# A change to a kernel

A Trainium2 kernel in Tile for eight cores. Each change is traced through the code before it is run; then its result is given, and at the end why.

## The inputs

From the reference program:

~~~python
D_MODEL = 1024
BATCH = 1
SEQ = 1024
DEPTH = 1
EPS = 1e-5
D_SSD = D_MODEL
SSD_HEAD_DIM = 64
SSD_HEADS = D_SSD // SSD_HEAD_DIM
SSD_GROUPS = 2
SSD_HEADS_PER_GROUP = SSD_HEADS // SSD_GROUPS
SSD_STATE = 128
CONV_WIDTH = 4
CHUNK = 128
D_XBC = D_SSD + 2 * SSD_GROUPS * SSD_STATE
D_ATTN = D_MODEL
ATTN_HEADS = 8
ATTN_QK_DIM = 64
ATTN_V_DIM = D_ATTN // ATTN_HEADS
D_QK = ATTN_HEADS * 2 * ATTN_QK_DIM
Q_BLOCK = 128
D_MIX = D_SSD + D_ATTN
SPLITS = [D_SSD,
          D_SSD + D_XBC,
          D_SSD + D_XBC + SSD_HEADS,
          D_SSD + D_XBC + SSD_HEADS + D_QK,
          D_SSD + D_XBC + SSD_HEADS + 2 * D_QK,
          D_SSD + D_XBC + SSD_HEADS + 2 * D_QK + D_ATTN]
D_IN_PROJ = SPLITS[-1] + D_ATTN
kernel_name = 'hybrid_ssd_diffattn_block'
_drawn_inputs = setup_float32
def setup_float32(seed: int = 0) -> dict:
    key = jax.random.key(0)
    ks = jax.random.split(key, 18)
    f32 = jnp.float32
    x = jax.random.normal(ks[0], (BATCH, SEQ, D_MODEL), f32)
    norm_gain = 1.0 + 0.02 * jax.random.normal(ks[1], (DEPTH, D_MODEL), f32)
    w_in = jax.random.normal(ks[2], (DEPTH, D_MODEL, D_IN_PROJ), f32) * D_MODEL ** -0.5
    conv_w = jax.random.normal(ks[3], (DEPTH, CONV_WIDTH, D_XBC), f32) * CONV_WIDTH ** -0.5
    conv_b = 0.02 * jax.random.normal(ks[4], (DEPTH, D_XBC), f32)
    u = jax.random.uniform(ks[5], (DEPTH, SSD_HEADS), f32)
    dt0 = jnp.exp(u * (math.log(0.1) - math.log(0.001)) + math.log(0.001))
    dt_bias = dt0 + jnp.log(-jnp.expm1(-dt0))
    a_log = jnp.log(jax.random.uniform(ks[6], (DEPTH, SSD_HEADS), f32, 1.0, 16.0))
    d_skip = 1.0 + 0.1 * jax.random.normal(ks[7], (DEPTH, SSD_HEADS), f32)
    ssd_norm_gain = 1.0 + 0.02 * jax.random.normal(ks[8], (DEPTH, D_SSD), f32)
    lambda_q1 = 0.1 * jax.random.normal(ks[9], (DEPTH, ATTN_QK_DIM), f32)
    lambda_k1 = 0.1 * jax.random.normal(ks[10], (DEPTH, ATTN_QK_DIM), f32)
    lambda_q2 = 0.1 * jax.random.normal(ks[11], (DEPTH, ATTN_QK_DIM), f32)
    lambda_k2 = 0.1 * jax.random.normal(ks[12], (DEPTH, ATTN_QK_DIM), f32)
    subln_gain = 1.0 + 0.02 * jax.random.normal(ks[13], (DEPTH, ATTN_V_DIM), f32)
    w_out = jax.random.normal(ks[14], (DEPTH, D_MIX, D_MODEL), f32) * D_MIX ** -0.5
    final_norm_gain = 1.0 + 0.02 * jax.random.normal(ks[15], (D_MODEL,), f32)
    return {'x': x, 'norm_gain': norm_gain, 'w_in': w_in, 'conv_w': conv_w,
            'conv_b': conv_b, 'dt_bias': dt_bias, 'a_log': a_log, 'd_skip': d_skip,
            'ssd_norm_gain': ssd_norm_gain, 'lambda_q1': lambda_q1,
            'lambda_k1': lambda_k1, 'lambda_q2': lambda_q2, 'lambda_k2': lambda_k2,
            'subln_gain': subln_gain, 'w_out': w_out, 'final_norm_gain': final_norm_gain}
def setup_float32(seed=0):
    import zlib
    import numpy as np
    out = dict(_drawn_inputs(seed))
    spreads = {}
    factors = {'conv_b': 3.783,
     'ssd_norm_gain': 21.381,
     'lambda_q1': 35.295,
     'lambda_k1': 51.372,
     'lambda_k2': 29.048,
     'subln_gain': 39.536,
     'final_norm_gain': 8.181,
     'lambda_q2': 8.0}
    for name, (base, spread) in spreads.items():
        noise = np.random.default_rng([zlib.crc32(name.encode()), seed]).standard_normal(out[name].shape)
        drawn = base * np.exp(spread * noise) if base else spread * noise
        out[name] = __import__('jax').numpy.asarray(drawn.astype(out[name].dtype))
    for name, factor in factors.items():
        out[name] = (out[name] * factor).astype(out[name].dtype)
    return out
def setup_inputs():
    return {k: jnp.asarray(v).astype(jnp.bfloat16) for k, v in setup_float32(0).items()}
~~~

## The kernel

This version passes the check below. Parts that the changes do not touch are left out, as marked.

~~~python
import ml_dtypes
import numpy as np
import concourse.bass as bass
from concourse import mybir
F32 = mybir.dt.float32
BF16 = mybir.dt.bfloat16
ALU = mybir.AluOpType
ACTF = mybir.ActivationFunctionType
PE = mybir.EngineType.PE
DVE = mybir.EngineType.DVE
ACT = mybir.EngineType.Activation
POOL = mybir.EngineType.Pool
NOSYNC = mybir.DependencyInfo(mybir.DependencyClass.NoSync, mybir.DependencyReason.DATA)
SYNC = mybir.DependencyInfo(mybir.DependencyClass.Sync, mybir.DependencyReason.DATA)
SHARD8 = ("core_a", "core_b", "hbm")
EPS = 1e-5
LAMBDA_INIT = 0.2
P = 128
HALF = 512
NEG = -1.0e30
OSC = 2.0 ** -8
OMAX = 1.6e18
OOVF = 3.4028235e38 * OSC * OSC
def input_shard_spec():
    return {
        "dt_bias": (None, SHARD8),
        "a_log": (None, SHARD8),
        "d_skip": (None, SHARD8),
    }
ORDER = """
# ... lines 31 to 38 left out
def _tables():
    i = np.arange(P)
    ident = np.eye(P, dtype=np.float32)
    triu = (i[:, None] <= i[None, :]).astype(np.float32)
    pat64 = (i[:, None] % 64 == i[None, :] % 64).astype(np.float32) / 1024.0
    pat32 = (i[:, None] % 32 == i[None, :] % 32).astype(np.float32) / 1024.0
    small = np.concatenate([ident, triu], axis=1).astype(ml_dtypes.bfloat16)
    pats = np.concatenate([pat64, pat32], axis=1)
    bias = (8.0 * 2.0 ** -(np.arange(8) + 1.0)).astype(np.float32)[:, None]
    mask = np.ones((8, 6), np.float32)
    mask[0, 0:3] = 0.0
    return small, pats, bias, mask
def kernel(tc, ins, outs):
    nc = tc.nc
# ... lines 53 to 58 left out
    mask_t = nc.inline_tensor(mask_np, name="tbl_mask")
    pid = nc.partition_id()
    from contextlib import ExitStack
    with ExitStack() as es:
        const = es.enter_context(tc.sbuf_pool(name="const", bufs=1))
        work = es.enter_context(tc.sbuf_pool(name="work", bufs=2))
        psA = es.enter_context(tc.psum_pool(name="psA", bufs=2))
        psD = es.enter_context(tc.psum_pool(name="psD", bufs=2))
        psS = es.enter_context(tc.psum_pool(name="psS", bufs=2))
        psW = es.enter_context(tc.psum_pool(name="psW", bufs=2))
        es.enter_context(tc.manual_schedule(engines={PE, DVE, ACT, POOL, mybir.EngineType.SP}))
        def act(out_, in_, func, **kw):
            return nc.scalar.activation(out_, in_, func, **kw)
        def gated(inst, after):
            tc.add_manual_dep(inst.ins, after.ins.name, SYNC, reason="bandwidth order")
            return inst
        def chain(prev, cur):
            return cur
        def bc(ap, shape):
            return ap.to_broadcast(shape)
        def silu_tanh(out_, z, t):
            nc.vector.scalar_tensor_tensor(out_, t, 1.0, z, ALU.add, ALU.mult)
        wsec = {}
        def wtile(name, n):
            t = const.tile([P, 8, n], BF16, name=f"w_{name}")
            wsec[name] = t
            return t
        def wload(eng, dst, off, k0=0, k1=8):
            return eng.dma_start(out=dst, in_=w_in[0, k0 * P:k1 * P, off].rearrange("(k p) n -> p k n", p=P))
        w_bc = wtile("bc", 512)
        w4 = const.tile([P, 4, 8, 128], BF16, name="w4")
        w_q, w_k, w_xs, w_zs = (w4[:, i, :, :] for i in range(4))
        wn = wtile("n", 258)
        kT = [const.tile([P, HALF], BF16, name=f"kT{i}") for i in range(2)]
        vN = [const.tile([P, 4, P], BF16, name=f"vN{i}") for i in range(2)]
        snd_bc = const.tile([P, 8, 2, 2, 64], BF16, name="snd_bc")
        rcv_bc = const.tile([P, 2, 2, 8, 64], BF16, name="rcv_bc")
        rcv_s = [const.tile([P, 8, 64], BF16, name=f"rcv_s{i}") for i in range(2)]
        snd_s = [const.tile([P, 8, 64], BF16, name=f"snd_s{i}") for i in range(2)]
        PIECES = [(0, 64), (512, 32), (768, 32)]
        snd_a = [const.tile([P, 8, n], BF16, name=f"snd_a{i}") for i, (_, n) in enumerate(PIECES)]
        rcv_a = [const.tile([P, 8, n], BF16, name=f"rcv_a{i}") for i, (_, n) in enumerate(PIECES)]
        snd_o = [const.tile([P, n * 8], BF16, name=f"snd_o{i}") for i, (_, n) in enumerate(PIECES)]
        rcv_o = [w_bc] + [w4[:, 2 * i:2 * i + 2, :, :].rearrange("p a k n -> p (a k n)").rearrange("p (r f) -> p r f", r=8) for i in range(2)]
        st = const.tile([P, 2, P], F32, name="st")
        stb = const.tile([P, 9, P], BF16, name="stb")
        xT = [const.tile([P, 8, 8, 64], BF16, name=f"xT{i}") for i in range(2)]
        xsR = [const.tile([P, 3 + HALF], BF16, name=f"xsR{i}") for i in range(2)]
        D = [dict() for _ in range(2)]
# ... lines 108 to 110 left out
        def exchange(dst, src, **kw):
            s = cc.sems[sem_i[0]]
            sem_i[0] += 1
            inc = cc.remote_dma_broadcast_einops(dst, src, remote_sem=s, **kw)
            return lambda: cc.wait_inc(s, inc, acquire=[dst])
        xo = const.tile([P, 1024], BF16, name="xo")
        xh = const.tile([P, 1024], BF16, name="xh")
        ngrow = const.tile([8, P], BF16, name="ngrow")
        grow = const.tile([9, P], BF16, name="grow")
        cwr = const.tile([4, 640], BF16, name="cwr")
        hmask = const.tile([P, 1], F32, name="hmask")
        small = const.tile([P, 256], BF16, name="small")
        patsT = const.tile([P, 256], F32, name="patsT")
        cb_row = const.tile([P, 5, 128], BF16, name="cb_row")
        conv_w, conv_b = ins["conv_w"], ins["conv_b"]
        ident, triu = small[:, 0:128], small[:, 128:256]
        ones = const.tile([P, 1], BF16, name="ones")
        mhalf = const.tile([P, 8], F32, name="mhalf")
        nc.vector.memset(mhalf[:], -0.5)
        warm = const.tile([P, 1], F32, name="warm")
        act(warm[:], mhalf[:, 0:1], ACTF.Tanh)
        nc.vector.memset(cb_row[:], 0.0)
        nc.vector.memset(ones[:], 1.0)
        nc.sync.dma_start(out=xo[0:64, :], in_=x[0, bass.ds(pid * 64, 64), :])
        nc.scalar.dma_start(out=xo[64:128, :], in_=x[0, bass.ds(pid * 64 + HALF, 64), :])
        nc.sync.dma_start(out=small[:], in_=small_t[:, :])
        nc.scalar.dma_start(out=ngrow[:], in_=ins["norm_gain"][0, :].rearrange("(k p) -> k p", p=P))
        nc.scalar.dma_start(out=cwr[:, 128:640], in_=conv_w[0, :, 1024:1536])
        nc.scalar.dma_start(out=cb_row[0:1, 1:5, :].rearrange("o b p -> o (b p)"), in_=conv_b[0:1, 1024:1536])
        nc.gpsimd.dma_start(out=xh[0:3, :], in_=x[0, bass.ds((pid * 64 + 1021) % 1024, 3), :])
        nc.gpsimd.dma_start(out=xh[3:6, :], in_=x[0, bass.ds(pid * 64 + 509, 3), :])
        nc.gpsimd.dma_start(out=hmask[0:6, :], in_=mask_t[bass.ds(pid, 1), :].rearrange("a p -> p a"))
        slope = const.tile([P, 1], F32, name="slope")
        nc.gpsimd.dma_start(out=slope[:], in_=bias_t[bass.ds(pid, 1), 0].partition_broadcast(P))
        nc.gpsimd.dma_start(out=cwr[:, 0:128], in_=conv_w[0, :, bass.ds(pid * 128, 128)])
        nc.gpsimd.dma_start(out=cb_row[0:1, 0, :], in_=conv_b[0:1, bass.ds(pid * 128, 128)])
        nc.gpsimd.dma_start(out=grow[0:8, :], in_=ins["ssd_norm_gain"][0, :].rearrange("(k p) -> k p", p=P))
        nc.gpsimd.dma_start(out=grow[8:9, :], in_=ins["subln_gain"][0:1, :])
        for k0 in (0, 4):
            wload(nc.sync, w_bc[:, k0:k0 + 4, :], slice(2048, 2560), k0, k0 + 4)
        wload(nc.sync, w_q, bass.ds(pid * 128 + 2576, 128))
        dtb = const.tile([P, 2], BF16, name="dtb")
        alog = const.tile([P, 2], BF16, name="alog")
        dsk = const.tile([P, 1], BF16, name="dsk")
        lamv = const.tile([P, 4, 64], BF16, name="lamv")
# ... lines 156 to 159 left out
        for i, nm in enumerate(("lambda_q1", "lambda_k1", "lambda_q2", "lambda_k2")):
            nc.sync.dma_start(out=lamv[:, i, :], in_=ins[nm][0, :].partition_broadcast(P))
        nc.gpsimd.memset(st[:, 0, :], 0.0)
        nc.gpsimd.memset(stb[:, 0, :], 0.0)
        nc.gpsimd.memset(xsR[0][:, 0:3], 0.0)
        pats = {64: patsT[:, 0:128], 32: patsT[:, 128:256]}
        cols = const.tile([P, 52], F32, name="cols")
        diag = const.tile([P, 5, 4, P], BF16, name="diag")
        def build_diag(blocks):
            for b in blocks:
                for t in range(4):
                    c = 32 + 4 * b + t
                    nc.vector.tensor_scalar(diag[:, b, t, :], ident, cols[:, c:c + 1], 0.5, ALU.mult, ALU.mult)
        dtbf = const.tile([P, 2], F32, name="dtbf")
        dskf = const.tile([P, 1], F32, name="dskf")
        aneg = const.tile([P, 2], F32, name="aneg")
        lprod = const.tile([P, 2, 64], F32, name="lprod")
        lsum = const.tile([P, 2], F32, name="lsum")
        lneg = const.tile([P, 1], F32, name="lneg")
        lexp = const.tile([P, 2], F32, name="lexp")
        sgh = const.tile([P, 8], F32, name="sgh")
        ag4 = const.tile([P, 1], F32, name="ag4")
        def small_consts():
            nc.vector.tensor_copy(dtbf[:], dtb[:])
            nc.vector.tensor_copy(dskf[:], dsk[:])
            act(aneg[:], alog[:], ACTF.Exp)
            nc.vector.tensor_scalar(aneg[:], aneg[:], -1.0, None, ALU.mult)
            for i in range(2):
                nc.vector.tensor_tensor_reduce(lprod[:, i, :], lamv[:, 2 * i, :], lamv[:, 2 * i + 1, :], 1.0, 0.0, ALU.mult, ALU.add, lsum[:, i:i + 1])
            act(lexp[:], lsum[:], ACTF.Exp)
            nc.vector.scalar_tensor_tensor(lneg[:], lexp[:, 1:2], -LAMBDA_INIT, lexp[:, 0:1], ALU.add, ALU.subtract)
            nc.vector.tensor_scalar(lneg[:], lneg[:], OSC, None, ALU.mult)
            nc.vector.tensor_scalar(sgh[:], cols[:, 8:16], 0.5, None, ALU.mult)
            nc.vector.tensor_scalar(ag4[:], cols[:, 16:17], 0.5 * (1.0 - LAMBDA_INIT), None, ALU.mult)
        wo = const.tile([P, 16, 1024], BF16, name="wo")
        ss = work.tile([P, 2], F32, name="ss")
        junk = wo[:, 0, :]
        act(junk[:, 0:512], xo[:, 0:512], ACTF.Square, accum_out=ss[:, 0:1])
        nc.vector.tensor_tensor_reduce(junk[:, 512:1024], xo[:, 512:1024], xo[:, 512:1024], 1.0, 1024 * EPS, ALU.mult, ALU.add, ss[:, 1:2])
        ms = work.tile([P, 1], F32, name="ms")
        nc.vector.tensor_scalar(ms[:], ss[:, 0:1], ss[:, 1:2], 1.0 / 1024, ALU.add, ALU.mult)
        rs = work.tile([P, 1], F32, name="rs")
        nc.gpsimd.tensor_tensor(rs[:], ms[:], mhalf[:, 0:1], ALU.pow)
        hss_ = work.tile([P, 1], F32, name="hss_")
        junk2 = wo[:, 1, :]
        act(junk2[0:6, :], xh[0:6, :], ACTF.Square, accum_out=hss_[0:6, :])
        nc.vector.tensor_scalar(xo[:], xo[:], rs[:], None, ALU.mult)
        hms = work.tile([P, 1], F32, name="ms")
        nc.vector.tensor_scalar(hms[0:6, :], hss_[0:6, :], 1.0 / 1024, EPS, ALU.mult, ALU.add)
        hrs = work.tile([P, 1], F32, name="rs")
        nc.gpsimd.tensor_tensor(hrs[0:6, :], hms[0:6, :], mhalf[0:6, 0:1], ALU.pow)
        prow = psD.tile([P, 8], BF16, name="pd")
        nc.tensor.transpose(prow[:], ngrow[:], ident[0:8, 0:8])
        nc.vector.tensor_copy(cols[:, 0:8], prow[:])
        xoT = const.tile([P, 8, 2, 67], BF16, name="xoT")
        pt = psA.tile([P, 8, 2, 64], BF16, name="ps")
        for k in range(8):
            nc.tensor.transpose(pt[:, k, :, :].rearrange("p h t -> p (h t)"), xo[:, k * P:(k + 1) * P], ident)
        ng_b = cols[:, 0:8].unsqueeze(2)
        gate0 = nc.vector.tensor_tensor(xoT[:, :, 0, 3:67], pt[:, :, 0, :], bc(ng_b, [P, 8, 64]), ALU.mult)
        wait_x0 = exchange(xT[0][:], xoT[:, :, 0, 3:67], repeat="R p k t -> S p k R t")
        nc.vector.tensor_scalar(xh[0:6, :], xh[0:6, :], hrs[0:6, :], hmask[0:6, :], ALU.mult, ALU.mult)
        nc.vector.tensor_tensor(xoT[:, :, 1, 3:67], pt[:, :, 1, :], bc(ng_b, [P, 8, 64]), ALU.mult)
        ph = psA.tile([P, 8, 2, 3], BF16, name="ps")
        for k in range(8):
            nc.tensor.transpose(ph[:, k, :, :].rearrange("p h t -> p (h t)"), xh[0:6, k * P:(k + 1) * P], ident[0:6, 0:6])
        for h in range(2):
            nc.vector.tensor_tensor(xoT[:, :, h, 0:3], ph[:, :, h, :], bc(ng_b, [P, 8, 3]), ALU.mult)
        biasT = const.tile([P, 1024], F32, name="biasT")
        nc.gpsimd.iota(biasT[:], [[1, 1024]], base=-896, channel_multiplier=-1, allow_small_or_imprecise_dtypes=True)
        nc.gpsimd.tensor_scalar(biasT[:], biasT[:], slope[:], 1.0, ALU.mult, ALU.mult)
        nc.gpsimd.affine_select(biasT[:], biasT[:], [[-1, 1024]], ALU.is_ge, NEG, base=896, channel_multiplier=1)
        gated(wload(nc.sync, w_k, bass.ds(pid * 128 + 3600, 128)), gate0)
        wload(nc.sync, wn[:, :, 0:128], bass.ds(pid * 128 + 4624, 128))
        wload(nc.sync, wn[:, :, 128:256], bass.ds(pid * 128 + 5648, 128))
        wload(nc.sync, wn[:, :, 256:258], bass.ds(pid * 2 + 2560, 2))
        wload(nc.sync, w_xs, bass.ds(pid * 128 + 1024, 128))
        wload(nc.sync, w_zs, bass.ds(pid * 128, 128))
        prow2 = psD.tile([P, 44], BF16, name="pd")
        for b in range(5):
            nc.tensor.transpose(prow2[:, 24 + 4 * b - 0:28 + 4 * b], cwr[:, b * P:(b + 1) * P], ident[0:4, 0:4])
        nc.tensor.transpose(prow2[:, 0:9], grow[:], ident[0:9, 0:9])
        nc.vector.tensor_copy(cols[:, 32:52], prow2[:, 24:44])
        nc.vector.tensor_copy(cols[:, 8:17], prow2[:, 0:9])
        build_diag((1, 2, 3, 4))
        nc.vector.tensor_scalar(cb_row[:], cb_row[:], 0.5, None, ALU.mult)
        raw = work.tile([P, 4, 2, 67], BF16, name="bcraw", bufs=1)
        for bp in range(2):
            pr = psA.tile([P, 2, 2, 67], F32, name="ps")
            prev = None
            for b in range(2):
                bb = 2 * bp + b
                for k in range(8):
                    prev = chain(prev, nc.tensor.matmul(pr[:, b, :, :], w_bc[:, k, bb * P:(bb + 1) * P], xoT[:, k, :, :], start=(k == 0), stop=(k == 7)))
            if bp == 0:
                act(raw[:, 0:2, :, :], pr[:], ACTF.Copy)
            else:
                nc.vector.tensor_copy(raw[:, 2:4, :, :], pr[:])
        pc = psA.tile([P, 4, 2, 64], F32, name="ps")
        prev = None
        for b in range(4):
            for t in range(4):
                prev = chain(prev, nc.tensor.matmul(pc[:, b, :, :], diag[:, 1 + b, t, :], raw[:, b, :, t:t + 64], start=(t == 0), stop=False))
            prev = chain(prev, nc.tensor.matmul(pc[:, b, :, :], cb_row[:, 1 + b, :], bc(ones[:], [P, 128]), start=False, stop=True))
        e = work.tile([P, 512], F32, name="xse")
        pcf = pc[:].rearrange("p b h t -> p (b h t)")
        act(e[:], pcf, ACTF.Tanh)
        sv = work.tile([P, 512], BF16, name="bcs", bufs=1)
        silu_tanh(sv[:], pcf, e[:])
# ... lines 269 to 273 left out
        wait_x0()
        wait_bc()
        wait_x1()
        build_diag((0,))
        small_consts()
        xres = [const.tile([P, n * 8], BF16, name=f"xres{i}") for i, (_, n) in enumerate(PIECES)]
        gfs = {n: const.tile([P, n * 8], BF16, name=f"gf{n}") for n in (64, 32)}
        def late_loads():
            for q4 in range(4):
                gated(nc.sync.dma_start(out=wo[:, q4 * 4:(q4 + 1) * 4, :], in_=w_out[0, q4 * 512:(q4 + 1) * 512, :].rearrange("(r p) d -> p r d", p=P)), D[0]["v_done"])
            for (t0, n), t in zip(PIECES, xres):
                f = n * 8
                for j in range(P // n):
                    nc.sync.dma_start(out=t[j * n:(j + 1) * n, :], in_=x[0, bass.ds(pid * n + t0, n), j * f:(j + 1) * f])
            for n, t in gfs.items():
                f = n * 8
                for j in range(P // n):
                    nc.sync.dma_start(out=t[j * n:(j + 1) * n, :], in_=ins["final_norm_gain"][j * f:(j + 1) * f].partition_broadcast(n))
            nc.sync.dma_start(out=patsT[:], in_=pats_t[:, :])
        def proj_T(hf, w):
            pq = psA.tile([P, HALF], F32, name="ps")
            for k in range(8):
                nc.tensor.matmul(pq[:], w[:, k, :], xT[hf][:, k, :, :], start=(k == 0), stop=(k == 7))
            return pq
        def stage_proj(hf):
# ... lines 299 to 301 left out
            d["qT"] = work.tile([P, HALF], BF16, name="qT")
            act(d["qT"][:], pq[:], ACTF.Copy)
            yield
            pk = proj_T(hf, w_k)
# ... lines 306 to 308 left out
            d["sza"] = work.tile([P, 4, P], BF16, name="sza")
            n = 258 if hf == 0 else 256
            for b in range(4):
                pn = psA.tile([P, n], F32, name="ps")
# ... lines 313 to 316 left out
                e = work.tile([P, P], F32, name="zae")
# ... lines 318 to 322 left out
        dtr = const.tile([P, 8, 2], F32, name="dtr")
        def stage_dt():
            pn = psD.tile([P, 4, 2], F32, name="pd")
# ... lines 326 to 330 left out
            ab = work.tile([P, 16], F32, name="ab", bufs=1)
            dtrf = dtr[:].rearrange("p c h -> p (c h)")
            nc.vector.scalar_tensor_tensor(ab[:], dtrf, -1.0, dtrf, ALU.mult, ALU.max)
            act(ab[:], ab[:], ACTF.Exp, scale=-1.0)
            act(ab[:], ab[:], ACTF.Ln, bias=1.0)
            dt = work.tile([P, 16], F32, name="dt", bufs=1)
            nc.vector.scalar_tensor_tensor(dt[:], dtrf, 0.0, ab[:], ALU.max, ALU.add)
            adt = work.tile([P, 8, 2], F32, name="adt", bufs=1)
            nc.vector.tensor_tensor(adt[:], dt[:].rearrange("p (c h) -> p c h", h=2), aneg[:].unsqueeze(1).to_broadcast([P, 8, 2]), ALU.mult)
            hi = work.tile([P, 16], BF16, name="adth", bufs=1)
            adtf = adt[:].rearrange("p c h -> p (c h)")
            nc.vector.tensor_copy(hi[:], adtf)
            lo = work.tile([P, 16], BF16, name="adtl", bufs=1)
# ... lines 344 to 347 left out
        def stage_xz(hf):
            d = D[hf]
            px = proj_T(hf, w_xs)
            yield
            act(xsR[hf][:, 3:3 + HALF], px[:], ACTF.Copy)
            if hf == 0:
                nc.vector.tensor_copy(xsR[1][:, 0:3], xsR[0][:, HALF:HALF + 3])
            yield
            pz = proj_T(hf, w_zs)
            yield
            e2 = work.tile([P, HALF], F32, name="xse")
            act(e2[:], pz[:], ACTF.Tanh, scale=0.5)
            d["szs"] = work.tile([P, HALF], BF16, name="szs")
            silu_tanh(d["szs"][:], pz[:], e2[:])
            yield
            pc = psA.tile([P, HALF], F32, name="ps")
            for t in range(4):
                nc.tensor.matmul(pc[:], diag[:, 0, t, :], xsR[hf][:, t:t + HALF], start=(t == 0), stop=False)
            nc.tensor.matmul(pc[:], cb_row[:, 0, :], bc(ones[:], [P, HALF]), start=False, stop=True)
            yield
            e = work.tile([P, HALF], F32, name="xse")
            act(e[:], pc[:], ACTF.Tanh)
            d["xs"] = work.tile([P, HALF], BF16, name="xsS")
            silu_tanh(d["xs"][:], pc[:], e[:])
            yield
        def tok_view(t, hf):
            if hf == 0:
                return t[:].rearrange("p s t -> p (s t)")
            return t[:].rearrange("p s (q t) -> p q s t", q=2)
        def stage_ssd(hf):
            d = D[hf]
            BT = rcv_bc[:, 0, hf, :, :].rearrange("p r t -> p (r t)")
            CT = rcv_bc[:, 1, hf, :, :].rearrange("p r t -> p (r t)")
            pa = psD.tile([P, 8], F32, name="pd")
            nc.tensor.matmul(pa[:], triu, d["hi"], start=True, stop=False)
            nc.tensor.matmul(pa[:], triu, d["lo"], start=False, stop=True)
            acs = work.tile([P, 8], F32, name="acs")
            nc.vector.tensor_copy(acs[:], pa[:])
            L = work.tile([P, 2, 4, P], BF16, name="L", bufs=1)
            ecs = work.tile([P, 2, 4, P], BF16, name="ecs", bufs=1)
            fin = work.tile([P, 2, 4, 2], F32, name="fin")
            for h in range(2):
                pb = psD.tile([P, 4, P], F32, name="pd")
                seg = work.tile([P, 4, P], F32, name="seg", bufs=1)
                prev = None
                for c in range(4):
                    prev = chain(prev, nc.tensor.matmul(pb[:, c, :], bc(d["hi"][:, 2 * c + h:2 * c + h + 1], [P, P]), triu, start=True, stop=False))
# ... lines 395 to 406 left out
            fe = work.tile([P, 2, 4, 2], F32, name="fe")
            act(fe[:], fin[:], ACTF.Exp)
            pcb = psD.tile([P, 4, P], F32, name="pd")
# ... lines 410 to 414 left out
            cbm = work.tile([P, 4, P], BF16, name="cbm", bufs=1)
            nc.vector.tensor_tensor(cbm[:], pcb[:], triu.unsqueeze(1).to_broadcast([P, 4, P]), ALU.mult)
            M = work.tile([P, 2, 4, P], BF16, name="M", bufs=1)
# ... lines 418 to 420 left out
            pxb = psD.tile([P, 8, P], BF16, name="pd")
# ... lines 422 to 430 left out
            bn = work.tile([P, 4, P], BF16, name="bn", bufs=1)
            act(bn[:], pbn, ACTF.Copy)
            xdt = work.tile([P, 8, 64], BF16, name="xdt")
            nc.vector.tensor_tensor(xdt[:], pxn, d["dt"].unsqueeze(2).to_broadcast([P, 8, 64]), ALU.mult)
            yield
            xdd = work.tile([P, 8, 64], BF16, name="xdd", bufs=1)
            nc.gpsimd.tensor_tensor(xdd[:], xdt[:], fe[:, 1, :, :].rearrange("p c h -> p (c h)").unsqueeze(2).to_broadcast([P, 8, 64]), ALU.mult)
            yield
            pst = psD.tile([P, 4, P], F32, name="pd")
# ... lines 440 to 450 left out
            py = psD.tile([P, 4, P], F32, name="pd")
            prev = None
            for c in range(4):
                g = hf * 4 + c
                for h in range(2):
                    hs = slice(h * 64, (h + 1) * 64)
                    prev = chain(prev, nc.tensor.matmul(py[hs, c, :], xdt[:, 2 * c + h, :], M[:, h, c, :], start=True, stop=False))
                    prev = chain(prev, nc.tensor.matmul(py[hs, c, :], stb[:, g, hs], d["CTd"][:, h, c * P:(c + 1) * P], start=False, stop=True))
            yield
            t1 = work.tile([P, HALF], BF16, name="yt1", bufs=1)
            nc.vector.scalar_tensor_tensor(t1[:], d["xs"][:], dskf[:], py[:].rearrange("p c l -> p (c l)"), ALU.mult, ALU.add)
            if hf == 0:
                nc.vector.tensor_tensor(tok_view(snd_s[hf], hf), t1[:], d["szs"][:], ALU.mult)
            else:
                q = lambda a: a.rearrange("p (q s t) -> p q s t", q=2, s=8)
                nc.vector.tensor_tensor(tok_view(snd_s[hf], hf), q(t1[:]), q(d["szs"][:]), ALU.mult)
            d["wait_s"] = exchange(rcv_s[hf][:], snd_s[hf][:], rearrange="R p S t -> S p R t")
            yield
        def CTd_of(d):
            if "CTd" not in d:
                d["CTd"] = work.tile([P, 2, HALF], BF16, name="CTd", bufs=1)
            return d["CTd"]
        att_wait = {}
        def attn(i):
            hf, b = divmod(i, 4)
            d = D[hf]
            nk = (i + 1) * P
            sn = work.tile([P, 2, 1024], F32, name="sn", bufs=3)
            nmx = work.tile([P, 2, 2], F32, name="nmx", bufs=4)
            nch = (nk + 511) // 512
            for ch in range(nch):
                k0, k1 = ch * 512, min(nk, ch * 512 + 512)
                pss = []
                for m in range(2):
                    ms_ = slice(m * 64, (m + 1) * 64)
                    ps = psS.tile([P, 512], F32, name="S")
                    nc.tensor.matmul(ps[:, 0:k1 - k0], d["qT"][ms_, b * P:(b + 1) * P], kT[ch][ms_, 0:k1 - k0], start=True, stop=True)
                    pss.append(ps)
                yield
                for m in range(2):
                    init = 3.0e38 if ch == 0 else nmx[:, m, ch - 1:ch]
                    t0 = 896 - i * P + k0
                    nc.vector.tensor_tensor_reduce(sn[:, m, k0:k1], pss[m][:, 0:k1 - k0], biasT[:, t0:t0 + k1 - k0], -0.125, init, ALU.add, ALU.min, nmx[:, m, ch:ch + 1])
                yield
            E = work.tile([P, 2, 1024], BF16, name="E", bufs=3)
            rsum = work.tile([P, 2], F32, name="rsum", bufs=3)
            for m in range(2):
                act(E[:, m, 0:nk], sn[:, m, 0:nk], ACTF.Exp, scale=-1.0, bias=nmx[:, m, nch - 1:nch], accum_out=rsum[:, m:m + 1])
                yield
            rr = work.tile([P, 2], F32, name="rr", bufs=3)
            nc.vector.reciprocal(rr[:], rsum[:])
            dg = work.tile([P, 2, P], BF16, name="dg", bufs=3)
            nc.gpsimd.tensor_scalar(dg[:, 0, :], ident, rr[:, 0:1], OSC, ALU.mult, ALU.mult)
            nc.gpsimd.tensor_scalar(dg[:, 1, :], ident, rr[:, 1:2], lneg[:], ALU.mult, ALU.mult)
            yield
            wT = work.tile([P, 8, P], BF16, name="wT")
            for g0 in range(0, i + 1, 4):
                g1 = min(i + 1, g0 + 4)
                pw = psW.tile([P, 4, P], F32, name="pw")
                for j in range(g0, g1):
                    for m in range(2):
                        nc.tensor.matmul(pw[:, j - g0, :], E[:, m, j * P:(j + 1) * P], dg[:, m, :], start=(m == 0), stop=(m == 1))
                yield
                act(wT[:, g0:g1, :], pw[:, 0:g1 - g0, :], ACTF.Copy)
                yield
            po = psW.tile([P, P], F32, name="pw")
            for j in range(i + 1):
                nc.tensor.matmul(po[:], wT[:, j, :], vN[j // 4][:, j % 4, :], start=(j == 0), stop=(j == i))
            osq = work.tile([P, P], BF16, name="osq")
            oss = work.tile([P, 1], F32, name="oss", bufs=3)
            oc = work.tile([P, P], BF16, name="oc", bufs=3)
            yield
            nc.vector.tensor_scalar(oc[:], po[:], OMAX, -OMAX, ALU.min, ALU.max)
            act(osq[:], oc[:], ACTF.Square, accum_out=oss[:])
            yield
            om = work.tile([P, 1], F32, name="om")
            nc.vector.tensor_scalar(om[:], oss[:], 1.0 / 128, EPS * OSC * OSC, ALU.mult, ALU.add)
            orr = work.tile([P, 1], F32, name="orr")
            nc.gpsimd.tensor_tensor(orr[:], om[:], mhalf[:, 0:1], ALU.pow)
            yield
            om2 = work.tile([P, 1], F32, name="om2")
            nc.vector.scalar_tensor_tensor(om2[:], oss[:], OOVF, orr[:], ALU.is_le, ALU.mult)
            ya = work.tile([P, P], BF16, name="ya")
            nc.vector.scalar_tensor_tensor(ya[:], oc[:], om2[:], d["sza"][:, b, :], ALU.mult, ALU.mult)
            yield
            pt_ = psW.tile([P, P], BF16, name="pw")
            nc.tensor.transpose(pt_[:], ya[:], ident)
            yield
            pc_ = 0 if i < 4 else 1 + (i - 4) // 2
            n = PIECES[pc_][1]
            r = P // n
            o = (i % 4 if i < 4 else i % 2) * r
            nc.vector.tensor_scalar(snd_a[pc_][:, o:o + r, :].rearrange("p s t -> p (s t)"), pt_[:], ag4[:], None, ALU.mult)
            if o + r == 8:
                att_wait[pc_] = exchange(rcv_a[pc_][:], snd_a[pc_][:], rearrange="R p S t -> S p R t")
            yield
        def out_mm(ps_, act_ap, r0, cnt, wbase, n):
            f = n * 8
            for r in range(cnt):
                for j in range(P // n):
                    nc.tensor.matmul(ps_[j * n:(j + 1) * n, 0:f], act_ap[:, r0 + r, :], wo[:, wbase + r, j * f:(j + 1) * f], start=(r == 0), stop=(r == cnt - 1))
        accs = {}
        def prep_s(hf):
            d = D[hf]
            d["wait_s"]()
            t2 = work.tile([P, 8, 64], BF16, name="t2")
            nc.vector.tensor_tensor(t2[:], rcv_s[hf][:], rcv_s[hf][:], ALU.mult)
            rg = work.tile([P, 8, 64], BF16, name="rg")
            nc.gpsimd.tensor_tensor(rg[:], rcv_s[hf][:], bc(sgh[:].unsqueeze(2), [P, 8, 64]), ALU.mult)
            d["t2"], d["rg"] = t2, rg
        def stage_out_s(pi):
# ... lines 562 to 566 left out
            pss = psA.tile([P, 2], F32, name="ps")
# ... lines 568 to 573 left out
            ms_ = work.tile([P, 2], F32, name="sms")
            nc.vector.tensor_scalar(ms_[:], pss[:], 0.25 / 512, EPS, ALU.mult, ALU.add)
            rs_ = work.tile([P, 2], F32, name="srs")
            nc.gpsimd.tensor_tensor(rs_[:], ms_[:], mhalf[:, 0:2], ALU.pow)
            prev_acc = xres[pi]
            for g in range(2):
                po = psA.tile([P, HALF], F32, name="ps")
                out_mm(po, d["rg"][:, :, ts], g * 4, 4, g * 4, n)
                yield
                acc = work.tile([P, HALF], F32, name=f"acc{g}", bufs=1 if g == 0 else 2)
# ... lines 584 to 586 left out
        def stage_out_a(pi):
# ... lines 588 to 590 left out
            po = psA.tile([P, HALF], F32, name="ps")
            out_mm(po, rcv_a[pi], 0, 8, 8, n)
            yield
            h = work.tile([P, HALF], F32, name="xse")
            nc.vector.tensor_tensor(h[:, 0:f], po[:, 0:f], accs[pi][:, 0:f], ALU.add)
            hs_ = work.tile([P, HALF], BF16, name="hsq", bufs=1)
            hss = work.tile([P, 1], F32, name="hss")
            act(hs_[:, 0:f], h[:, 0:f], ACTF.Square, accum_out=hss[:])
            yield
            pm = psA.tile([P, 1], F32, name="ps")
            nc.tensor.matmul(pm[:], pats[n], hss[:], start=True, stop=True)
            yield
            hm = work.tile([P, 1], F32, name="hm")
            nc.vector.tensor_scalar(hm[:], pm[:], EPS, None, ALU.add)
            hr = work.tile([P, 1], F32, name="hr")
# ... lines 606 to 612 left out
        def stage_late():
            late_loads()
            yield
        def stage_dts():
            stage_dt()
            yield
        def stage_prep(hf):
            prep_s(hf)
            yield
        def dense():
            for hf in range(2):
                yield from stage_proj(hf)
                if hf == 0:
                    yield from stage_late()
                yield from stage_xz(hf)
# ... lines 628 to 638 left out
~~~

## The check

Each version is built for the chip and then run in the instruction-level simulator with its race detector on. The run must end, and the outputs must be finite and agree with the reference within bounds. A version can fail by a data race, a semaphore race, a deadlock, NaN or inf, wrong values, a read of memory that it has not written, or a refusal by the build. The simulator fills memory that was never written with NaN and refuses most reads of bytes that still belong to an earlier tile. Tile gives a tile its slot at its first write; tiles of one tag take their slots in the order in which the code first writes them, while other ready work may be reordered; a deadlock over slots is found when the kernel is built. The race detector takes semaphore waits and drains, with what follows from them, as order. Queue order serves between TensorE's matmuls and transposes, except in the row-tile case below; on another engine it does not order a compute instruction's write after an earlier compute instruction's read, whatever the distance. It also counts as data races, when nothing orders them, two engines on one PSUM bank and 32-partition quadrant, reads included; two matmuls from different row tiles of one tiling mode into one bank and quadrant; and two Pool instructions in which different Q7 cores both read or both write the same 16 partitions, the cores being counted from each operand's start partition. A wait on an engine's compute instruction covers its earlier compute instructions. Most reads of SBUF or PSUM bytes last written under another tensor's name are refused, padding included.

## Change 1, to the kernel above

~~~diff
--- before.py
+++ after.py
@@ -1,3 +1,4 @@
+import math
 import ml_dtypes
 import numpy as np
 import concourse.bass as bass
@@ -18,9 +19,10 @@
 P = 128
 HALF = 512
 NEG = -1.0e30
-OSC = 2.0 ** -8
+OSC = 2.0 ** -20
+LN_OSC = -20.0 * math.log(2.0)
 OMAX = 1.6e18
-OOVF = 3.4028235e38 * OSC * OSC
+FMAX = 3.4028235e38
 def input_shard_spec():
     return {
         "dt_bias": (None, SHARD8),
@@ -78,6 +80,7 @@
             return ap.to_broadcast(shape)
         def silu_tanh(out_, z, t):
             nc.vector.scalar_tensor_tensor(out_, t, 1.0, z, ALU.add, ALU.mult)
+        wo = const.tile([P, 16, 1024], BF16, name="wo")
         wsec = {}
         def wtile(name, n):
             t = const.tile([P, 8, n], BF16, name=f"w_{name}")
@@ -113,15 +116,14 @@
             sem_i[0] += 1
             inc = cc.remote_dma_broadcast_einops(dst, src, remote_sem=s, **kw)
             return lambda: cc.wait_inc(s, inc, acquire=[dst])
-        xo = const.tile([P, 1024], BF16, name="xo")
-        xh = const.tile([P, 1024], BF16, name="xh")
+        xo, xh = wo[:, 3, :], wo[:, 2, :]
         ngrow = const.tile([8, P], BF16, name="ngrow")
-        grow = const.tile([9, P], BF16, name="grow")
+        grow = const.tile([10, P], BF16, name="grow")
         cwr = const.tile([4, 640], BF16, name="cwr")
         hmask = const.tile([P, 1], F32, name="hmask")
         small = const.tile([P, 256], BF16, name="small")
         patsT = const.tile([P, 256], F32, name="patsT")
-        cb_row = const.tile([P, 5, 128], BF16, name="cb_row")
+        cb_row = const.tile([P, 4, 128], BF16, name="cb_row")
         conv_w, conv_b = ins["conv_w"], ins["conv_b"]
         ident, triu = small[:, 0:128], small[:, 128:256]
         ones = const.tile([P, 1], BF16, name="ones")
@@ -136,14 +138,14 @@
         nc.sync.dma_start(out=small[:], in_=small_t[:, :])
         nc.scalar.dma_start(out=ngrow[:], in_=ins["norm_gain"][0, :].rearrange("(k p) -> k p", p=P))
         nc.scalar.dma_start(out=cwr[:, 128:640], in_=conv_w[0, :, 1024:1536])
-        nc.scalar.dma_start(out=cb_row[0:1, 1:5, :].rearrange("o b p -> o (b p)"), in_=conv_b[0:1, 1024:1536])
+        nc.scalar.dma_start(out=cb_row[0:1, :, :].rearrange("o b p -> o (b p)"), in_=conv_b[0:1, 1024:1536])
         nc.gpsimd.dma_start(out=xh[0:3, :], in_=x[0, bass.ds((pid * 64 + 1021) % 1024, 3), :])
         nc.gpsimd.dma_start(out=xh[3:6, :], in_=x[0, bass.ds(pid * 64 + 509, 3), :])
         nc.gpsimd.dma_start(out=hmask[0:6, :], in_=mask_t[bass.ds(pid, 1), :].rearrange("a p -> p a"))
         slope = const.tile([P, 1], F32, name="slope")
         nc.gpsimd.dma_start(out=slope[:], in_=bias_t[bass.ds(pid, 1), 0].partition_broadcast(P))
         nc.gpsimd.dma_start(out=cwr[:, 0:128], in_=conv_w[0, :, bass.ds(pid * 128, 128)])
-        nc.gpsimd.dma_start(out=cb_row[0:1, 0, :], in_=conv_b[0:1, bass.ds(pid * 128, 128)])
+        nc.gpsimd.dma_start(out=grow[9:10, :], in_=conv_b[0:1, bass.ds(pid * 128, 128)])
         nc.gpsimd.dma_start(out=grow[0:8, :], in_=ins["ssd_norm_gain"][0, :].rearrange("(k p) -> k p", p=P))
         nc.gpsimd.dma_start(out=grow[8:9, :], in_=ins["subln_gain"][0:1, :])
         for k0 in (0, 4):
@@ -164,11 +166,12 @@
         nc.gpsimd.memset(xsR[0][:, 0:3], 0.0)
         pats = {64: patsT[:, 0:128], 32: patsT[:, 128:256]}
         cols = const.tile([P, 52], F32, name="cols")
-        diag = const.tile([P, 5, 4, P], BF16, name="diag")
+        cvx = const.tile([P, 5], F32, name="cvx")
+        diag = const.tile([P, 4, 4, P], BF16, name="diag")
         def build_diag(blocks):
             for b in blocks:
                 for t in range(4):
-                    c = 32 + 4 * b + t
+                    c = 36 + 4 * b + t
                     nc.vector.tensor_scalar(diag[:, b, t, :], ident, cols[:, c:c + 1], 0.5, ALU.mult, ALU.mult)
         dtbf = const.tile([P, 2], F32, name="dtbf")
         dskf = const.tile([P, 1], F32, name="dskf")
@@ -188,10 +191,8 @@
                 nc.vector.tensor_tensor_reduce(lprod[:, i, :], lamv[:, 2 * i, :], lamv[:, 2 * i + 1, :], 1.0, 0.0, ALU.mult, ALU.add, lsum[:, i:i + 1])
             act(lexp[:], lsum[:], ACTF.Exp)
             nc.vector.scalar_tensor_tensor(lneg[:], lexp[:, 1:2], -LAMBDA_INIT, lexp[:, 0:1], ALU.add, ALU.subtract)
-            nc.vector.tensor_scalar(lneg[:], lneg[:], OSC, None, ALU.mult)
             nc.vector.tensor_scalar(sgh[:], cols[:, 8:16], 0.5, None, ALU.mult)
             nc.vector.tensor_scalar(ag4[:], cols[:, 16:17], 0.5 * (1.0 - LAMBDA_INIT), None, ALU.mult)
-        wo = const.tile([P, 16, 1024], BF16, name="wo")
         ss = work.tile([P, 2], F32, name="ss")
         junk = wo[:, 0, :]
         act(junk[:, 0:512], xo[:, 0:512], ACTF.Square, accum_out=ss[:, 0:1])
@@ -203,7 +204,7 @@
         hss_ = work.tile([P, 1], F32, name="hss_")
         junk2 = wo[:, 1, :]
         act(junk2[0:6, :], xh[0:6, :], ACTF.Square, accum_out=hss_[0:6, :])
-        nc.vector.tensor_scalar(xo[:], xo[:], rs[:], None, ALU.mult)
+        nc.vector.tensor_scalar(xo, xo, rs[:], None, ALU.mult)
         hms = work.tile([P, 1], F32, name="ms")
         nc.vector.tensor_scalar(hms[0:6, :], hss_[0:6, :], 1.0 / 1024, EPS, ALU.mult, ALU.add)
         hrs = work.tile([P, 1], F32, name="rs")
@@ -238,10 +239,10 @@
         prow2 = psD.tile([P, 44], BF16, name="pd")
         for b in range(5):
             nc.tensor.transpose(prow2[:, 24 + 4 * b - 0:28 + 4 * b], cwr[:, b * P:(b + 1) * P], ident[0:4, 0:4])
-        nc.tensor.transpose(prow2[:, 0:9], grow[:], ident[0:9, 0:9])
+        nc.tensor.transpose(prow2[:, 0:10], grow[:], ident[0:10, 0:10])
         nc.vector.tensor_copy(cols[:, 32:52], prow2[:, 24:44])
-        nc.vector.tensor_copy(cols[:, 8:17], prow2[:, 0:9])
-        build_diag((1, 2, 3, 4))
+        nc.vector.tensor_copy(cols[:, 8:18], prow2[:, 0:10])
+        build_diag((0, 1, 2, 3))
         nc.vector.tensor_scalar(cb_row[:], cb_row[:], 0.5, None, ALU.mult)
         raw = work.tile([P, 4, 2, 67], BF16, name="bcraw", bufs=1)
         for bp in range(2):
@@ -259,8 +260,8 @@
         prev = None
         for b in range(4):
             for t in range(4):
-                prev = chain(prev, nc.tensor.matmul(pc[:, b, :, :], diag[:, 1 + b, t, :], raw[:, b, :, t:t + 64], start=(t == 0), stop=False))
-            prev = chain(prev, nc.tensor.matmul(pc[:, b, :, :], cb_row[:, 1 + b, :], bc(ones[:], [P, 128]), start=False, stop=True))
+                prev = chain(prev, nc.tensor.matmul(pc[:, b, :, :], diag[:, b, t, :], raw[:, b, :, t:t + 64], start=(t == 0), stop=False))
+            prev = chain(prev, nc.tensor.matmul(pc[:, b, :, :], cb_row[:, b, :], bc(ones[:], [P, 128]), start=False, stop=True))
         e = work.tile([P, 512], F32, name="xse")
         pcf = pc[:].rearrange("p b h t -> p (b h t)")
         act(e[:], pcf, ACTF.Tanh)
@@ -274,7 +275,8 @@
         wait_x0()
         wait_bc()
         wait_x1()
-        build_diag((0,))
+        nc.vector.tensor_scalar(cvx[:, 0:4], cols[:, 32:36], 0.5, None, ALU.mult)
+        nc.vector.tensor_scalar(cvx[:, 4:5], cols[:, 17:18], 0.5, None, ALU.mult)
         small_consts()
         xres = [const.tile([P, n * 8], BF16, name=f"xres{i}") for i, (_, n) in enumerate(PIECES)]
         gfs = {n: const.tile([P, n * 8], BF16, name=f"gf{n}") for n in (64, 32)}
@@ -360,10 +362,12 @@
             d["szs"] = work.tile([P, HALF], BF16, name="szs")
             silu_tanh(d["szs"][:], pz[:], e2[:])
             yield
-            pc = psA.tile([P, HALF], F32, name="ps")
-            for t in range(4):
-                nc.tensor.matmul(pc[:], diag[:, 0, t, :], xsR[hf][:, t:t + HALF], start=(t == 0), stop=False)
-            nc.tensor.matmul(pc[:], cb_row[:, 0, :], bc(ones[:], [P, HALF]), start=False, stop=True)
+            pc = work.tile([P, HALF], F32, name="xse")
+            nc.gpsimd.tensor_scalar(pc[:], xsR[hf][:, 0:HALF], cvx[:, 0:1], cvx[:, 4:5], ALU.mult, ALU.add)
+            for t in range(1, 4):
+                pt1 = work.tile([P, HALF], F32, name="xsp", bufs=1)
+                nc.gpsimd.tensor_scalar(pt1[:], xsR[hf][:, t:t + HALF], cvx[:, t:t + 1], 1.0, ALU.mult, ALU.mult)
+                nc.gpsimd.tensor_tensor(pc[:], pc[:], pt1[:], ALU.add)
             yield
             e = work.tile([P, HALF], F32, name="xse")
             act(e[:], pc[:], ACTF.Tanh)
@@ -476,7 +480,7 @@
             d = D[hf]
             nk = (i + 1) * P
             sn = work.tile([P, 2, 1024], F32, name="sn", bufs=3)
-            nmx = work.tile([P, 2, 2], F32, name="nmx", bufs=4)
+            nmx = work.tile([P, 2, 2], F32, name="nmx", bufs=8)
             nch = (nk + 511) // 512
             for ch in range(nch):
                 k0, k1 = ch * 512, min(nk, ch * 512 + 512)
@@ -493,23 +497,35 @@
                     nc.vector.tensor_tensor_reduce(sn[:, m, k0:k1], pss[m][:, 0:k1 - k0], biasT[:, t0:t0 + k1 - k0], -0.125, init, ALU.add, ALU.min, nmx[:, m, ch:ch + 1])
                 yield
             E = work.tile([P, 2, 1024], BF16, name="E", bufs=3)
-            rsum = work.tile([P, 2], F32, name="rsum", bufs=3)
+            rsum = work.tile([P, 2], F32, name="rsum", bufs=8)
             for m in range(2):
-                act(E[:, m, 0:nk], sn[:, m, 0:nk], ACTF.Exp, scale=-1.0, bias=nmx[:, m, nch - 1:nch], accum_out=rsum[:, m:m + 1])
-                yield
-            rr = work.tile([P, 2], F32, name="rr", bufs=3)
-            nc.vector.reciprocal(rr[:], rsum[:])
-            dg = work.tile([P, 2, P], BF16, name="dg", bufs=3)
-            nc.gpsimd.tensor_scalar(dg[:, 0, :], ident, rr[:, 0:1], OSC, ALU.mult, ALU.mult)
-            nc.gpsimd.tensor_scalar(dg[:, 1, :], ident, rr[:, 1:2], lneg[:], ALU.mult, ALU.mult)
+                b_ = nmx[:, m, nch - 1:nch]
+                if m == 0:
+                    b_ = work.tile([P, 1], F32, name="nmxb", bufs=8)
+                    nc.gpsimd.tensor_scalar(b_[:], nmx[:, m, nch - 1:nch], LN_OSC, None, ALU.add)
+                    b_ = b_[:]
+                act(E[:, m, 0:nk], sn[:, m, 0:nk], ACTF.Exp, scale=-1.0, bias=b_, accum_out=rsum[:, m:m + 1])
+                yield
+            rr = work.tile([P, 1], F32, name="rr", bufs=8)
+            nc.vector.reciprocal(rr[:], rsum[:, 1:2])
+            cf = work.tile([P, 1], F32, name="cf", bufs=8)
+            nc.vector.tensor_scalar(cf[:], rr[:], rsum[:, 0:1], lneg[:], ALU.mult, ALU.mult)
+            W = E[:, 1, :]
+            for g0 in range(0, i + 1, 4):
+                g1 = min(i + 1, g0 + 4)
+                gs = slice(g0 * P, g1 * P)
+                (nc.gpsimd if i < 4 else nc.vector).tensor_scalar(W[:, gs], E[:, 1, gs], cf[:], None if i >= 4 else 1.0, ALU.mult, *(() if i >= 4 else (ALU.mult,)))
+                nc.gpsimd.tensor_tensor(W[:, gs], W[:, gs], E[:, 0, gs], ALU.add)
+            eps2 = work.tile([P, 2], F32, name="eps2", bufs=8)
+            nc.gpsimd.tensor_scalar(eps2[:, 0:1], rsum[:, 0:1], rsum[:, 0:1], EPS, ALU.mult, ALU.mult)
+            nc.gpsimd.tensor_scalar(eps2[:, 1:2], rsum[:, 0:1], rsum[:, 0:1], FMAX, ALU.mult, ALU.mult)
             yield
             wT = work.tile([P, 8, P], BF16, name="wT")
             for g0 in range(0, i + 1, 4):
                 g1 = min(i + 1, g0 + 4)
-                pw = psW.tile([P, 4, P], F32, name="pw")
+                pw = psW.tile([P, 4, P], BF16, name="pw")
                 for j in range(g0, g1):
-                    for m in range(2):
-                        nc.tensor.matmul(pw[:, j - g0, :], E[:, m, j * P:(j + 1) * P], dg[:, m, :], start=(m == 0), stop=(m == 1))
+                    nc.tensor.transpose(pw[:, j - g0, :], W[:, j * P:(j + 1) * P], ident)
                 yield
                 act(wT[:, g0:g1, :], pw[:, 0:g1 - g0, :], ACTF.Copy)
                 yield
@@ -517,19 +533,19 @@
             for j in range(i + 1):
                 nc.tensor.matmul(po[:], wT[:, j, :], vN[j // 4][:, j % 4, :], start=(j == 0), stop=(j == i))
             osq = work.tile([P, P], BF16, name="osq")
-            oss = work.tile([P, 1], F32, name="oss", bufs=3)
+            oss = work.tile([P, 1], F32, name="oss", bufs=8)
             oc = work.tile([P, P], BF16, name="oc", bufs=3)
             yield
             nc.vector.tensor_scalar(oc[:], po[:], OMAX, -OMAX, ALU.min, ALU.max)
             act(osq[:], oc[:], ACTF.Square, accum_out=oss[:])
             yield
-            om = work.tile([P, 1], F32, name="om")
-            nc.vector.tensor_scalar(om[:], oss[:], 1.0 / 128, EPS * OSC * OSC, ALU.mult, ALU.add)
-            orr = work.tile([P, 1], F32, name="orr")
+            om = work.tile([P, 1], F32, name="om", bufs=8)
+            nc.vector.tensor_scalar(om[:], oss[:], 1.0 / 128, eps2[:, 0:1], ALU.mult, ALU.add)
+            orr = work.tile([P, 1], F32, name="orr", bufs=8)
             nc.gpsimd.tensor_tensor(orr[:], om[:], mhalf[:, 0:1], ALU.pow)
             yield
-            om2 = work.tile([P, 1], F32, name="om2")
-            nc.vector.scalar_tensor_tensor(om2[:], oss[:], OOVF, orr[:], ALU.is_le, ALU.mult)
+            om2 = work.tile([P, 1], F32, name="om2", bufs=8)
+            nc.vector.scalar_tensor_tensor(om2[:], oss[:], eps2[:, 1:2], orr[:], ALU.is_le, ALU.mult)
             ya = work.tile([P, P], BF16, name="ya")
             nc.vector.scalar_tensor_tensor(ya[:], oc[:], om2[:], d["sza"][:, b, :], ALU.mult, ALU.mult)
             yield
~~~

### Trace

1. The diff, in order.
- Constants: `OSC` 2^-8 to 2^-20; `LN_OSC`, `FMAX` new; `OOVF` gone.
- `wo` is declared earlier; `xo, xh` become `wo[:, 3, :]`, `wo[:, 2, :]`.
- `grow` has 10 rows; `cb_row` 4 blocks; the xs part of `conv_b` goes to `grow[9:10]`.
- `diag` has 4 blocks, column base 36; `cvx` [P,5] F32 is new.
- `lneg` loses its `OSC` factor.
- `prow2[:, 0:10]`, `cols[:, 8:18]`; bc conv indices drop by one.
- `stage_xz`: five matmuls per half in a psA bank become Pool arithmetic in tags `xse` (bufs 2) and `xsp` (bufs 1).
- `attn`: new `nmxb`, `cf`, `eps2`; `dg` removed; W in place on `E[:, 1, :]`; transposes into a BF16 `pw`; small tags get bufs 8.

2. `xo`, `xh` inside `wo`. Do rows 2 and 3 collide with the junk rows? `junk = wo[:, 0, :]` and `junk2 = wo[:, 1, :]` are other rows of the [16, 1024] free space. `xo` is written by two DMAs over partitions 0:64 and 64:128, then read by ACT (0:512) and DVE (512:1024), scaled in place, and transposed eight times. `xh` is written on rows 0:3 and 3:6, and every read uses `[0:6, ...]`. Nothing unwritten is read.

3. Who overwrites these bytes? `late_loads` with q4=0 writes `wo[:, 0:4, :]`, covering both. These are accesses to one tile, so the tracked write-after-read edges run from the transposes (PE) and scalings (DVE) to that DMA. The transposes come earlier in the code, so the DMA waits on nothing later and no cycle arises. The name is the same throughout, so the other-tensor rule is not touched. The exchange source is `xoT`, not `xo`, so no remote send reads the replaced bytes. Bare `xo[:]` became `xo` on the one printed whole-tile use.

4. `grow` and `cols`. Rows 0:8, 8:9 and 9:10 each have a DMA, so all ten are written before `transpose(prow2[:, 0:10], grow[:], ident[0:10, 0:10])`. The Trainium skill's PSUM page says a 2-byte transpose writes slots in pairs; ten from slot 0 is even and aligned. The cwr transposes fill 24+4b..27+4b, up to 43. The reads are 0:10 and 24:44, all written. `cols[:, 17]` is the bias of channel pid*128+p, and `cols[:, 32:36]` its four taps.

5. `diag` and `cb_row`. For b=0, t=0 the column is 36, for b=3, t=3 it is 51, the last of 52. Formerly block 1 gave 32+4=36, so the renumbering is exact. `cb_row[0:1, :, :]` takes 4*128=512 values from `conv_b[1024:1536]`, after the memset. Printed users are `diag[:, b]` and `cb_row[:, b]`, b 0..3. Closed.

6. The Pool conv. `cvx[:, 0:4]` is half the taps, `cvx[:, 4:5]` half the bias, written by DVE before `stage_xz`. t=0: pc = x[0:512]*c0 + bias. t=1, 2, 3: pt1 = x[t:t+512]*ct, then pc += pt1. The t=3 read ends at column 515 = 3+HALF. Columns 0:3 of `xsR[0]` come from the memset, those of `xsR[1]` from the DVE copy, the rest from ACT. The result is 0.5*(conv+b), the value the diag path gave. All operands are SBUF, which Pool needs; both pointer scalars are F32.

7. Can pt1 in one `xsp` slot race? At t=2 a Pool `tensor_scalar` writes bytes that the t=1 `tensor_tensor` reads. These are separate tiles, so the slot release, which depends on all accessors, gates the second write; Pool queue order is not needed. That tile's accessors all precede the new write in code, so this is not a deadlock. All operands start at partition 0, so each Q7 core stays on its own 16 partitions. The pc read-after-write pairs are ordinary tracked edges.

8. Does `xse` with two slots lock? Per half: e2, pc, e. e2 is last read by `silu_tanh(d["szs"]...)`, before the yield that precedes pc. e takes e2's slot while pc lives; both end at the `xs` silu. The next e2 is first written after that, because `dense` uses `yield from`, one stage after another. Two slots suffice. stage_xz is partly left out; the printed uses close this.

9. Algebra of `attn`. With s = `sn` and n = `nmx`, E0 = 2^-20*exp(n-s), because `b_` is nmx + LN_OSC and exp(-20 ln 2) = 2^-20. rsum0 = 2^-20*S0, rsum1 = S1. cf = (1/S1)*rsum0*lneg. W = E1*cf + E0 = rsum0*(P0 + lneg*P1). So po is rsum0 times the wanted output. `lneg` is rightly unscaled now, since rsum0 already holds OSC.

10. Normalisation: om = oss/128 + EPS*rsum0^2, and oc*om^-0.5 drops the scale rsum0. The overflow test is oss <= FMAX*rsum0^2, the old one with rsum0 in place of OSC. Range: S0 lies in [1, 1024], rsum0 in [2^-20, 2^-10]; EPS*rsum0^2 is at least about 9e-18, and FMAX*rsum0^2 about 3e26 to 3.2e32. The product is rsum0*rsum0 first, so no overflow. Any clamped entry gives oss >= 2.5e36, above the threshold, so the factor is 0 as intended; 128*(1.6e18)^2 = 3.3e38 stays finite.

11. Can cf be inf? The old `dg` multiplied ident by rr and lneg; an infinite lneg would make 0*inf NaN off the diagonal there, and the old version passed. In the new code rr <= 1 and rsum0 <= 2^-10 shrink lneg further. Masked entries are 0 in E0 and E1, hence 0 in W.

12. W in trips: i=0 has one group, columns 0:128, on Pool; i=3 covers 0:512, on Pool; i=7 has groups 0:512 and 512:1024, DVE multiply then Pool add. Each column is written by the exps over 0:nk, nk=(i+1)*128. Does the in-place multiply damage rsum? rsum is a separate tile filled by `accum_out`. BF16 rounding of product, then of sum, is comparable with the former bf16 `dg` and `wT`.

13. Transposes: `pw` [P,4,P] BF16 is 1 KiB, inside its bank; the input W and output are both bf16, width 128 is even, and no accumulation is needed. wT[keys, queries] = W transposed, the same layout that E matmul dg produced. ACT reads only `0:g1 - g0`, written by the transposes. The former accumulation in `pw` and its reads of `dg` leave together.

14. Slots and yields: the E loop yields twice, then once after eps2, as before with dg, so `ORDER` drives the same step count. The bufs 8 tags cover all eight attn calls without reuse. E, sn, wT, oc keep their counts and end at the same points. SBUF shrinks: xo and xh 4096 B, diag 1024, cb_row 256, dg 1536 out; xsp 2048 and small tiles in.

15. Operand legality: the `nmxb` Pool `tensor_scalar` has an immediate and no second operation, unlike other Pool uses, which pass two. Nothing printed refuses it, and the Trainium skill does not say otherwise. om takes an immediate and a pointer; `eps2` a pointer and an immediate, like the old dg.

16. Weighing: no fault was found. The riskiest new accesses are the reuse of `wo[:, 2:4, :]` before `late_loads`, closed by edges within the one tile `wo`, and pt1's single slot, closed by its release. The residual doubt is the one-operation Pool `tensor_scalar` and rounding in W. The forecast is a pass.

Verdict before the run: it passes the check (chance of passing: 80 in 100).

### Result

The version passed the check.

## Why change 1 passed

A near version deadlocked:

~~~text
concourse.bass_interp.DeadlockException: Deadlock detected!
Tile eps2_728 (needed by I-729, InstTensorScalarPtr from kernel.py::520) is waiting for a slot of tag 'eps2' (without tag= or offset=, a tile's tag is its name) of pool 'work' (bufs=3); all of that tag's slots are held by eps2_577, eps2_632, eps2_694.
If the tiles on a line above must be live at the same time, raise bufs= for their tag or give some of them another tag.
Core 0, ins I-730, InstTensorScalarPtr from kernel.py::521 deadlocked waiting for instruction I-729, InstTensorScalarPtr from kernel.py::520 to start in instruction I-730
[cut]
~~~

From that version to this one (the hunks that bear on the fault; 3 others are left out):

~~~diff
--- before.py
+++ after.py
@@ -517,5 +517,5 @@
                 (nc.gpsimd if i < 4 else nc.vector).tensor_scalar(W[:, gs], E[:, 1, gs], cf[:], None if i >= 4 else 1.0, ALU.mult, *(() if i >= 4 else (ALU.mult,)))
                 nc.gpsimd.tensor_tensor(W[:, gs], W[:, gs], E[:, 0, gs], ALU.add)
-            eps2 = work.tile([P, 2], F32, name="eps2", bufs=3)
+            eps2 = work.tile([P, 2], F32, name="eps2", bufs=8)
             nc.gpsimd.tensor_scalar(eps2[:, 0:1], rsum[:, 0:1], rsum[:, 0:1], EPS, ALU.mult, ALU.mult)
             nc.gpsimd.tensor_scalar(eps2[:, 1:2], rsum[:, 0:1], rsum[:, 0:1], FMAX, ALU.mult, ALU.mult)
@@ -540,10 +540,10 @@
             act(osq[:], oc[:], ACTF.Square, accum_out=oss[:])
             yield
-            om = work.tile([P, 1], F32, name="om")
+            om = work.tile([P, 1], F32, name="om", bufs=8)
             nc.vector.tensor_scalar(om[:], oss[:], 1.0 / 128, eps2[:, 0:1], ALU.mult, ALU.add)
-            orr = work.tile([P, 1], F32, name="orr")
+            orr = work.tile([P, 1], F32, name="orr", bufs=8)
             nc.gpsimd.tensor_tensor(orr[:], om[:], mhalf[:, 0:1], ALU.pow)
             yield
-            om2 = work.tile([P, 1], F32, name="om2")
+            om2 = work.tile([P, 1], F32, name="om2", bufs=8)
             nc.vector.scalar_tensor_tensor(om2[:], oss[:], eps2[:, 1:2], orr[:], ALU.is_le, ALU.mult)
             ya = work.tile([P, P], BF16, name="ya")
~~~

The change could most easily have broken on the life of `eps2`. It is written on Pool right after W, but read much later: `eps2[:, 0:1]` by om and `eps2[:, 1:2]` by om2, after the transposes, the `po` matmuls and the square. The removed `dg` ended at the `pw` matmuls, so its `bufs=3` did not carry over.

The near version kept `bufs=3`. Its message states that `eps2_728`, needed by I-729, waits while `eps2_577`, `eps2_632` and `eps2_694` hold all the slots, and that I-730, the second `eps2` instruction, waits for I-729 to start. A slot is freed only after all accesses to its tile (a Tile rule). Likely the holders could not finish because their `pow` into `orr`, which om2 needs, sat on Pool behind I-729 in the manual order. The message does not name that pair, and `ORDER` is left out.

Here `name="eps2", bufs=8` gives each of the blocks i = 0 to 7 its own slot, so no first write of `eps2` waits for a release. The tags `om`, `orr` and `om2` were raised in the same step. Whether `eps2` alone would have sufficed is not run.

The trace in hindsight. The forecast was right. Step 14 decided it: "The bufs 8 tags cover all eight attn calls without reuse". It did not trace how much longer `eps2` lives than `dg`, and step 16 ranked `wo` and pt1 as riskiest instead of this slot count. Recounted, one sentence is false: step 8 calls `stage_xz` partly left out, but its body is printed whole. The slot count that step 8 draws from it is unaffected. Step 14 rests on left-out driver lines for the calls and on `ORDER` for the interleaving, though `PIECES` fits eight blocks. Step 3 saw only the `xT[0]` exchange; the other x exchange is left out. Step 8 does depend on the left-out lines of `stage_out_a`. The result settles step 15's one-operation Pool `tensor_scalar` as far as the build and simulator go, and the rounding of W within the check's bounds; it shows nothing about the chip.

To carry over. When a pipelined stage under a manual schedule gains a tile that is written early and read only near its end, count how many iterations can hold it at once against `bufs`, rather than copying the count of the tile it replaces.
